# A change to a kernel

A Trainium2 kernel in raw Bass. Each change is traced through the code before it is run; then its result is given, and at the end why.

## The inputs

From the reference program:

~~~python
D_MODEL = 2048
BATCH = 1
SEQ = 256
DEPTH = 1
GRID_W = 64
CTX_LEN = 256
MIX_W = D_MODEL
GDN_W = MIX_W // 2
HYENA_W = MIX_W - GDN_W
GDN_HEADS = 8
GDN_HEAD_DIM = GDN_W // GDN_HEADS
GDN_CONV = 5
GDN_CHUNK = 64
HYENA_CONV = 3
HYENA_EMB = 33
HYENA_FILTER_W = 64
HYENA_DECAY_TARGET = 1e-2
HYENA_FAST_PCT = 0.3
HYENA_SLOW_PCT = 1.5
D_FF = ((8 * D_MODEL // 3 + 255) // 256) * 256
EPS = 1e-6
COL_K = 0
COL_V = COL_K + GDN_W
COL_Q = COL_V + GDN_W
COL_BETA = COL_Q + GDN_W
COL_Z = COL_BETA + 4 * GDN_HEADS
COL_HY = COL_Z + GDN_W
IN_COLS = COL_HY + 3 * HYENA_W
kernel_name = "hybrid_gdn_hyena_prefix_dit_block"
~~~

The reference program's inputs, by name, type and shape:

~~~text
x: float32 [1, 256, 2048]
c: float32 [1, 2048]
ctx: float32 [1, 256, 2048]
c_ctx: float32 [2048]
w_mod: float32 [1, 2048, 12288]
b_mod: float32 [1, 12288]
norm_pre_mix: float32 [1, 2048]
norm_post_mix: float32 [1, 2048]
norm_pre_ffn: float32 [1, 2048]
norm_post_ffn: float32 [1, 2048]
w_in: float32 [1, 2048, 7200]
conv_qkv: float32 [1, 5, 3072]
a_log: float32 [1, 2, 8]
dt_bias: float32 [1, 2, 8]
gdn_norm: float32 [1, 128]
conv_hy: float32 [1, 3, 3072]
conv_hy_b: float32 [1, 3072]
filt_w1: float32 [1, 33, 64]
filt_b1: float32 [1, 64]
filt_freq1: float32 [1, 64]
filt_w2: float32 [1, 64, 64]
filt_b2: float32 [1, 64]
filt_freq2: float32 [1, 64]
filt_w3: float32 [1, 64, 64]
filt_b3: float32 [1, 64]
filt_freq3: float32 [1, 64]
filt_w4: float32 [1, 64, 2048]
hyena_bias: float32 [1, 1024]
w_out: float32 [1, 2048, 2048]
w_gate: float32 [1, 2048, 5632]
w_up: float32 [1, 2048, 5632]
w_down: float32 [1, 5632, 2048]
~~~

## The kernel

This version passes the check below. Parts that the changes do not touch are left out, as marked.

~~~python
from contextlib import ExitStack
import numpy as np
import concourse.bass as bass
from concourse import mybir
F32 = mybir.dt.float32
F32R = mybir.dt.float32r
BF16 = mybir.dt.bfloat16
I32 = mybir.dt.int32
ALU = mybir.AluOpType
ACT = mybir.ActivationFunctionType
P = 128
D = 2048
KT_N = D // P
SEQ = 256
# ... lines 15 to 66 left out
    def at(self, t):
        p = next(p for p in reversed(list(self.phases.values())) if t >= p.base)
        return p, (t - p.base) // p.n, (t - p.base) % p.n
# ... lines 70 to 84 left out
        before = sum(1 for t in range(p.base) if self.raw[t] == s)
# ... lines 86 to 103 left out
    C, S = np.cos(t * w), np.sin(t * w)
# ... lines 105 to 118 left out
def build(nc, A, out):
    ctx = ExitStack()
    with ctx:
        base0 = (nc.sbuf_base + 63) // 64 * 64
        KB = 1024
        def at(name, kb, shape, dt=F32):
            return nc.alloc_sbuf_tensor_at(name, shape, dt, offset=base0 + int(kb * KB))
# ... lines 126 to 137 left out
        tabs = at("tabs", 126, [P, 7, NCHUNK, 2 * HEADS])
        gt = at("g_tok", 123.25, [P, NCHUNK, 2 * HEADS])
        vec = at("vectors", 127.75, [P, 4, KT_N])
        modc = at("mod", 128, [P, 2, 96])
        bmod = at("bmod", 128.75, [P, 96])
        taps = at("taps", 129.125, [P, HEADS, 15])
        hytaps = at("hytaps", 129.625, [P, HEADS, 9])
        hybias = at("hy_biases", 129.90625, [P, HEADS, 3])
        small = at("small", 130, [P, 64])
        cvec = at("c_vec", 130.5, [P, 3, 2 * KT_N])
        hv = [at(f"head_vectors{u}", kb, [P, 7 * NCHUNK * 2]) for u, kb in enumerate((131, 205.0625))]
        gst = at("g_static", 131.25, [P, 2, 2, NCHUNK])
        gtr = at("g_tok_hi_lo", 123.5, [P, 2, NCHUNK, 2 * HEADS], F32R)
        ss = at("sumsq", 131.375, [P, 4, 6])
        ct = at("head_taps", 131.5, [P, 15])
        hct = at("hy_taps", 131.625, [P, 12])
        mct = at("middle_taps", 131.5625, [P, 3])
        hmct = at("hy_middle_taps", 131.6875, [P, 6])
        scal = at("scales", 131.75, [P, 2, 2, KT_N])
        mixf = at("mix_f32", 132, [P, HEADS, SEQ])
        x0 = at("hy_x0", 140, [P, HEADS, SEQ])
        silu = [at("k_silu", 140, [P, 2, SEQ]), at("v_silu", 142, [P, 2, SEQ]), at("q_silu", 144, [P, 1, SEQ])]
        th = at("conv_tanh", 145, [P, 2, SEQ])
        zbuf = at("z_raw", 147, [P, SEQ])
        utok = at("u_tok", 148, [P, 2, HY_CH])
        pre = at("pre_conv", 156, [P, 2, SEQ + 4])
        cx1 = at("hy_x1", 158.0625, [P, SEQ])
        cvh = at("hy_v", 159.0625, [P, SEQ])
        zs = at("z_silu", 160.0625, [P, SEQ])
        G0_ = 161.0625
        qT = at("q_T", G0_, [P, 2, P])
        bA, bM, bY, bDT, bD, bBeta = (at(n, G0_ + 1 + 2 * q, [P, NCHUNK, P])
                                      for q, n in enumerate(("A", "M", "YT", "DT", "D", "beta_rows")))
        ex = at("decay_kq", G0_ + 13, [P, 2, P])
        ktok, vtok, kT, qe = ([at(f"{n}{u}", G0_ + 14 + 8 * u + 2 * q, [P, NCHUNK, P]) for u in range(2)]
                              for q, n in enumerate(("k_tok", "v_tok", "k_T", "qe")))
        bZ = [at(f"Z{d}", G0_ + 30 + 2 * d, [P, NCHUNK, P]) for d in range(2)]
        att, bS, vt = ([at(f"{n}{d}", G0_ + 34 + 2 * q + d, [P, 2, P]) for d in range(2)] for q, n in enumerate(("attn", "S", "v_new")))
        vs = [at(f"v_scaled{d}", G0_ + 40 + 0.5 * d, [P, P]) for d in range(2)]
        oraw = at("o_raw", G0_ + 41, [P, 2, P])
        strict = at("strict_squares", 204.0625, [P, 2, P])
        trir = at("triangles", 205.75, [P, 2, P], F32R)
        bMr, bYr, bDTr, bDr = (at(n, G0_ + 1 + 2 * q, [P, NCHUNK, P], F32R)
                               for q, n in ((1, "g_f_hi"), (2, "g_b_lo"), (3, "g_f_lo"), (4, "g_b_hi")))
        rqe = at("q_scales", 205.3125, [P, 4])
        ssb = at("sumsq_o", 205.375, [P, 4, 2])
        xc = at("xc", 156, [P, KT_N, TOK])
        xsq = [at(f"x_sq{u}", kb, [P, 4, TOK]) for u, kb in enumerate((188, 148))]
        rr = at("rms", 192, [P, 3, TOK])
        rows = at("mod_rows", 198, [P, TOK])
        cpad = at("c_padded", 201.0625, [P, KT_N, 32])
        sel = at("row_select", 203.0625, [P, 2])
        mraw = [at(f"w_mod_raw{s}", kb, [P, TILE]) for s, kb in enumerate((88, 104, 96, 112, 64, 72, 140, 188, 24, 148))]
        mraw_h = [at(f"w_mod_raw_h{j}", kb, [P, TILE]) for j, kb in enumerate((164, 172, 180, 148))]
        MOD_SLOT = [0, 1, 2, 3, 4, 5, 6, 0, 1, 2, 3, 4, 5, 9, 6, 0, 4, 5, 6, 4, 5, 7, 8, 6, 4, 8, 6, 4, 8, 5, 4, 6]
        macc_h = at("w_mod_sum_h", 80, [P, 512])
        mpiece_h = [at(f"w_mod_piece_h{s}", 82 + 2 * s, [P, 512]) for s in range(3)]
        macc_o = at("w_mod_sum_o", 148, [P, 4, 512])
        mtile_o = [at(f"w_mod_tile_o{s}", 188 + 8 * s, [P, TILE]) for s in range(2)]
        macc_d = at("w_mod_sum_d", 22, [P, 512])
        mpiece_d = [at(f"w_mod_piece_d{s}", 24 + 2 * s, [P, 512]) for s in range(4)]
        gb = at("gate_rows", 158.0625, [P, 2, TOK])
        filt = at("filt", 8, [P, 2, 2 * HY_CH])
        dft_f = at("dft_front", 24, [P, 2, 2, SEQ])
        fm = at("filter_mlp", 28, [P, 4, SEQ])
        hb0 = at("hy_bias", 36, [1, HY_CH])
        fw = at("filter_w", 40, [P, 3 * FW + 2 * HY_CH])
        ab = at("taps_sum_diff", 48, [P, 2, 2, HY_CH])
        kri_f = [at(f"k_re_im_front{part}", kb, [P, 2, 4, SEQ]) for part, kb in enumerate((132, 148))]
        win = at("window", 80, [P, 2, HY_CH])
        wrates = at("window_rates", 32, [1, HY_CH])
        fv = at("filter_v", 207.0625, [FW, 8])
        kri = at("k_re_im", 32, [P, KT_N, TOK])[:, :, SEQ:]
        dft = at("dft", 80, [P, 4, 2, SEQ])
        pp = [[at(f"prod{part}{f}", kb, [P, HY_CH]) for f, kb in enumerate(kbs)]
              for part, kbs in enumerate(((162.0625, 166.0625), (170.0625, 179.0625)))]
        hyt = at("hy_products", 175.0625, [P, 2, 2, SEQ])
        mh = at("mix_hi", 0, [P, KT_N, SEQ], F32R)
        ml = at("mix_lo", 16, [P, KT_N, SEQ], F32R)
        xres = at("x_res", 32, [P, KT_N, SEQ])
# ... lines 218 to 223 stand in the diff
        h2h, h2l = h2[:, :, 0], h2[:, :, 1]
        fhi = at("ff_hi", 131.75, [P, FF_T, SEQ], F32R)
        flo = (at("ff_lo_a", 48, [P, 12, SEQ], F32R), at("ff_lo_b", 175.75, [P, 32, SEQ], F32R))
        fs = at("ff_silu", 60, [P, 2, SEQ])
        fa = at("ff_act", 62, [P, 2, SEQ])
        gs = at("ff_gate", 120, [P, 2, SEQ])
        uh = at("ff_up", 122, [P, 2, SEQ])
        scal2 = at("scales2", 131, [P, 3, KT_N])
        dn = at("down_out", 0, [P, 2, D])
        dsq = at("down_sq", 16, [P, 2, 512])
        r3 = at("rms3", 21, [P, 4, 2])
        dss = at("down_sumsq", 21.0625, [P, 4, 2])
        rdiag = at("rms_diagonal", 20, [P, 2, P])
        res = at("result", 48, [P, KT_N, SEQ])
        G = [ctx.enter_context(nc.psum_tensor(f"g{i}", [P, 512], F32)) for i in range(6)]
        O = [ctx.enter_context(nc.psum_tensor(f"o{i}", [P, 512], F32)) for i in range(2)]
        GA = Phase("gates", 1, 1, [2], [1])
        H0, Hf = Phase("head0", 3, 1, [2, 1, 0], [0, 3, 0]), Phase("heads_first", 6, 1, [1, 0] * 3, [1, 0] * 3)
        H = Phase("heads", 12, 3, [1, 0] * 6, [1, 0] * 6, joined=True)
        HT = Phase("heads_tail", 11, 1, [1, 0] * 5 + [1], [1, 0] * 5 + [1])
        W0, W = Phase("out0", 2, 1), Phase("out", 14, 1)
        Fa0 = Phase("ffa0", 4, 1, [2, 0, 1, 2], [0, 2, 1, 0])
        Fa, Fb = Phase("ffa", 4, 5, RAW_OF_4, [1, 0] * 2), Phase("ffb", 4, 16, RAW_OF_4, [1, 0] * 2)
        DN_TILES = FF_T // 4
        DN = Phase("down", 44, 1, split=[1, 0] * 22, loads=[2 if q in (2, 5, 8) else 1 for q in range(DN_TILES)] * 4)
        st = Stream([GA, H0, Hf, H, HT, W0, W, Fa0, Fa, Fb, DN])
        st.plan()
        N_CONST, N_HEAD_CONST = 2, 6
        in_order = lambda a, p, first: (A[a], [first + j for j in range(p.n)], p.n)
        of_heads = lambda h: [7 * (h + 1) + j for j in range(3)] + [7 * h + j for j in range(3, 6)]
        src = {"gates": in_order("w_gates_t", GA, 0), "head0": in_order("w_heads_t", H0, 0),
               "heads_first": (A["w_heads_t"], of_heads(0), 0), "heads": (A["w_heads_t"], of_heads(1) + of_heads(2), 14),
               "heads_tail": (A["w_heads_t"], [7 * HEADS - 4, 7 * HEADS - 3, 7 * HEADS - 2] + [7 * h + 6 for h in range(HEADS)], 0),
               "out0": in_order("w_out_t", W0, 0), "out": in_order("w_out_t", W, 2),
               "ffa0": in_order("w_ff_t", Fa0, 0), "ffa": in_order("w_ff_t", Fa, 4),
               "ffb": in_order("w_ff_t", Fb, 24)}
        DNK = 11
        kri_d = nc.dram_tensor("k_re_im_spilled", (P, KT_N, SEQ), F32, kind="Internal").ap()
        landed = [sem(f"raw_landed{s}") for s in range(RAW_SLOTS)]
        hi_ready, lo_ready, w_used = sem("w_hi_ready"), sem("w_lo_ready"), sem("w_tile_used")
        head_consts_in = sem("head_consts_in")
        c_in, consts_in, res_in, stored = sem("c_in"), sem("consts_in"), sem("res_in"), sem("stored")
        x_in = [sem(f"x_in{j}") for j in range(4)]
        cs_ready, cs_act, xsq_done, xsum_done, xn_done = sem("c_ready"), sem("c_act"), sem("x_squared"), sem("x_summed"), sem("x_normed")
        xsq_used, xsum_rows = sem("x_sq_used"), sem("x_sum_rows")
        mod_landed = [sem(f"mod_landed{s}") for s in range(len(mraw))]
        lev_in, rates_in, rates_pe, win_ready = sem("lev_in"), sem("window_rates_in"), sem("window_rates_spread"), sem("window_ready")
        mod_used, rows_out, rows_t, mod_cols = sem("mod_tile_used"), sem("mod_rows_out"), sem("mod_rows_t"), sem("mod_cols")
        mpiece_landed, mtile_landed, dpiece_landed = ([sem(f"mod_{n}_landed{s}") for s in range(c)]
                                                      for n, c in (("head", 3), ("out", 2), ("down", 4)))
        first_landed, first_used = [sem(f"mod_first_landed{j}") for j in range(4)], sem("mod_first_used")
        mtile_done, macc_used = sem("mod_late_piece_done"), sem("mod_sum_used")
        scal_ready, hx_ready, h_hi, h_lo = sem("scales_ready"), sem("h_ctx_scaled"), sem("h_hi_ready"), sem("h_lo_ready")
        gates_act, gates_dve, gates_t = sem("gates_act"), sem("gates_dve"), sem("gates_pe")
        evac, taps_done, tanh_st, silu_done = sem("head_tile_out"), sem("conv_taps_done"), sem("conv_tanh"), sem("silu_done")
        z_tanh, zs_done, uh_t, uh_out = sem("z_tanh"), sem("z_silu_done"), sem("uh_transposed"), sem("uh_out")
        inv_pe, inv_act, inv_dve = sem("inverse_pe"), sem("inverse_act"), sem("inverse_dve")
        beta_rows, att_done = sem("beta_rows"), sem("attention_done")
        scan_pe, scan_act, scan_dve = ([sem(f"scan_{n}_{m}") for m in "fb"] for n in ("pe", "act", "dve"))
        o_pe, o_act, o_dve = sem("o_pe"), sem("o_act"), sem("o_dve")
        filt_in, filt_in2, fl_pe, fl_act, fl_dve = (sem("filter_mlp_in"), sem("filter_in"), sem("filter_pe"), sem("filter_act"),
                                                    sem("filter_dve"))
        filt_zero = sem("filter_first_back_tap_zero")
        filt_pad, filt_in_w = sem("filter_rows_padded"), sem("filter_inner_weights_in")
        kri_out, kri_in, dft_in = sem("k_re_im_stored"), sem("k_re_im_back"), sem("dft_back")
        hy_u, hy_p, hy_b, hy_y = sem("hyena_transformed"), sem("hyena_products"), sem("hyena_back"), sem("hyena_out")
        y_hi, y_lo, mix_hi, mix_lo = sem("hyena_hi"), sem("hyena_lo"), sem("mix_hi_ready"), sem("mix_lo_ready")
        wo_free, wo_sq, wo_sum, post1 = sem("out_bank_free"), sem("out_sq"), sem("out_sq_used"), sem("res_done")
        r_ln, r_exp, r_done, h2_s = sem("rms2_log_ready"), sem("rms2_first_ready"), sem("rms2_ready"), sem("h2_scaled")
        s2_sq, s2_sum, h2_f, h2_hi, h2_lo = sem("res_sq"), sem("res_sq_used"), sem("h2_f32"), sem("h2_hi"), sem("h2_lo")
        ff_half, ff_gate = sem("ff_half_out"), sem("ff_gate_summed")
        ff_silu, ff_act, ff_hi, ff_lo = sem("ff_silu"), sem("ff_act"), sem("ff_hi"), sem("ff_lo")
        dn_free, dn_sq, dn_y, dn_r = sem("down_banks_free"), sem("down_sq"), sem("down_last_out"), sem("down_rms_ready")
        dn_t, fin = sem("down_turned"), sem("result_ready")
        LV = range(1, 7)
        STEPS = {"ip": ["tok", "dec", "dT", "kT", "qT", "kk", "u"] + [x for l in LV for x in (f"DN{l}", f"Y{l}", f"UT{l}") if x != "DN1"],
                 "ia": ["lf0", "lf1", "vt", "sq", "e1", "e2", "qn", "kT", "qT", "qe"] + [x for l in LV for x in (f"X{l}", f"Y{l}") if x != "X1"],
                 "iv": ["hv", "nr", "kt", "A", "U0", "D1", "ag"] + [x for l in LV for x in (f"M{l}", f"DT{l}", f"D{l}") if x != "D1"] + ["Z"],
                 "sp": ["z0", "s0", "k1", "z1", "s1", "k2", "z2", "s2", "k3", "z3"],
                 "sa": ["vs0", "vs1", "vs2", "vn2", "vn3"],
# ... lines 304 to 349 left out
        IDN, TRI, ONES = sq[:, 0], (sq[:, 1], sq[:, 2]), sq[:, 3]
# ... lines 351 to 409 left out
        def column_sums(pe, n, sums, bank, b0, b1):
            pe.wait_ge(mtile_done, n)
            for b in range(b0, b1):
                last = pe.matmul(bank[:, SEQ + b:SEQ + b + 1], sums[b // 4][:, b % 4 * P:(b % 4 + 1) * P], ONES[:, 0:1],
# ... lines 414 to 594 left out
        def gates_pe(pe, slot):
# ... lines 596 to 600 left out
            elif slot == 3:
# ... lines 602 to 604 left out
                pe.matmul(G[2][:, 0:64], ONES, gt[:, :, :], start=True, stop=True).then_inc(gates_t, 1)
# ... lines 606 to 665 left out
        def _(pe):
# ... lines 667 to 689 left out
                last.then_inc(rows_t, 1)
            def gates_part(k0, k1):
                if k0 == 0:
                    tile_ready(pe, GA, 0, 0)
                for k in range(k0, k1):
                    pe.wait_ge(h_lo, k + 1)
                    last = mm3(pe, G[2][:, :TOK], GA.split[0], k, hh[:, k, :], hl[:, k, :], k == 0, k == KT_N - 1)
                return last
            def squares(j):
                pe.wait_ge(xsq_done, j + 1)
                for kk in range(4):
                    last = pe.matmul(G[0][32 * kk:32 * kk + 32, :], ONES[:, 0:32], xsq[j % 2][:, kk], start=(j == 0), stop=(j == 3))
                last.then_inc(xsq_used, 1)
            def squares_sum():
                pe.wait_ge(xsum_rows, 1)
                pe.matmul(G[2][:, :], ONES, rr[:, 2], start=True, stop=True).then_inc(xsum_done, 1)
            def mlp(l):
                filter_mlp_pe(pe, l)
            def taps_(s0, s1):
                for s in range(s0, s1):
                    filter_taps_pe(pe, s)
            def spectrum(n):
                filter_dft_pe(pe, n // 2, n % 2)
            def first_chunk(j):
                pe.wait_ge(first_landed[j], 16)
                for kk in range(4):
                    last = pe.matmul(G[5][32 * kk:32 * kk + 32, :], cpad[:, 4 * j + kk], mraw_h[j][:, kk * 512:(kk + 1) * 512],
                                     start=(j == 0), stop=(j == 3))
                last.then_inc(first_used, 1)
            def spin(n):
                for _ in range(n):
                    pe.matmul(G[5][:, :], ONES, sqt[:, 0:4 * P], start=True, stop=True)
            def rates():
                pe.wait_ge(rates_in, 16)
                for n in range(2):
                    last = pe.matmul(G[1 + n][:, :], ONES[0:1, :], wrates[:, n * 512:(n + 1) * 512], start=True, stop=True)
                last.then_inc(rates_pe, 1)
            def spectra(n0, n1):
                for n in range(n0, n1):
                    spectrum(n)
            def k_part(k0, k1):
                head_piece(pe, H0, 0, 0, "k", k0, k1)
            def v_part(k0, k1):
                head_piece(pe, H0, 0, 1, "v", k0, k1)
            def q_part(k0, k1):
                head_piece(pe, H0, 0, 2, "q", k0, k1)
            pe.wait_ge(c_in, 32)
            rates()
            mlp(0)
            mlp(1)
            pe.wait_ge(cs_ready, 1)
            chunk(0, lambda: (squares(0), squares(1), mlp(2)), lambda: (squares(2), spin(2), taps_(0, 3)),
                  lambda: (squares(3), squares_sum(), taps_(3, 8)))
            chunk(1)
            chunk(2, lambda: spectra(0, 2), lambda: spectra(2, 3), lambda: spectra(3, 5), lambda: spectra(5, 7))
            chunk(3, lambda: spectra(7, 8), lambda: spectra(8, 10), lambda: spectra(10, 11), lambda: spectra(11, 13))
            chunk(4, lambda: spectra(13, 15), lambda: spectra(15, 16), lambda: gates_part(0, 2), lambda: gates_part(2, 4))
            chunk(5, lambda: k_part(0, 2), lambda: k_part(2, 4), lambda: gates_part(4, 6), lambda: gates_part(6, 8))
            chunk(6, lambda: k_part(4, 6), lambda: k_part(6, 8), lambda: gates_part(8, 10), lambda: gates_part(10, 12))
            chunk(7, lambda: k_part(8, 10), lambda: k_part(10, 12), lambda: v_part(0, 2))
            rows_to_columns(7)
            v_part(2, 8)
            gates_part(12, KT_N).then_inc(w_used, 1)
            k_part(12, KT_N)
            v_part(8, KT_N)
            first_chunk(0)
            gates_pe(pe, 1)
            q_part(0, 4)
            first_chunk(1)
            gates_pe(pe, 3)
            q_part(4, 8)
            first_chunk(2)
            q_part(8, 12)
            first_chunk(3)
            q_part(12, KT_N)
            head_pe(pe, Hf, 0, 0, 0, 0)
            for i in range(H.iters):
                head_pe(pe, H, i, 0, 2 * i + 1, 1)
                head_pe(pe, H, i, 6, 2 * i + 2, 0)
            tail_pe(pe)
            def out_tile(j):
                tile_ready(pe, W, 0, j)
                pe.wait_ge(wo_free, j + 3)
# ... lines 773 to 788 stand in the diff
            column_sums(pe, HEAD_PIECES + 16, sums, G[2], 0, 8)
            keep_warm(18)
            column_sums(pe, HEAD_PIECES + 32, sums, G[2], 8, 16).then_inc(macc_used, 1)
            keep_warm(12)
            pe.wait_ge(post1, 1)
            keep_warm(4)
            for k in range(KT_N):
                pe.wait_ge(s2_sq, k // 4 + 1 if k < 12 else k - 8)
                pe.matmul(G[3][:, :SEQ], ONES, xsq2[:, k % 8], start=(k == 0), stop=(k == KT_N - 1)).then_inc(s2_sum, 1)
                if k in (3, 7):
                    keep_warm(3)
            keep_warm(8)
            pe.wait_ge(r_done, 2)
            keep_warm(6)
            def ff_tiles(p, i, m0, j0=0):
                for j in range(j0, 4):
                    tile_ready(pe, p, i, j)
                    b = (O[0], O[1], G[2], G[3])[j]
                    pe.wait_ge(ff_act, m0 + 2 * i + j // 2 + 1)
                    for k in range(KT_N):
                        last = mm_pair(pe, b, p.split[j], k, h2[:, k], h2h[:, k], k == 0, k == KT_N - 1)
                    last.then_inc(w_used, 1)
            tile_ready(pe, Fa0, 0, 1)
            pe.wait_ge(ff_act, 1)
            for k in range(KT_N):
                pe.wait_ge(h2_lo, k + 1)
                for j in range(2):
                    last = mm_pair(pe, O[j], Fa0.split[j], k, h2[:, k], h2h[:, k], k == 0, k == KT_N - 1)
                    if k == KT_N - 1:
                        last.then_inc(w_used, 1)
            ff_tiles(Fa0, 0, 0, 2)
            with pe.Fori(0, Fa.iters) as i:
                ff_tiles(Fa, i, 2)
            with pe.Fori(0, Fb.iters) as i:
                ff_tiles(Fb, i, 12)
            for i in range(DN.iters):
                for j in range(DN.n):
                    n, q = DN_GROUP(i, j)
                    tile_ready(pe, DN, i, j)
                    if q == 0 and n < 2:
                        pe.wait_ge(ff_act, FF_T + n + 1)
                    elif q == 0:
                        pe.wait_ge(dn_free, n - 1)
                    if n == 0 and q in (0, DN_TILES - 1):
                        pe.wait_ge(ff_lo, FF_T - 4 if q == 0 else FF_T)
                    for kk in range(4):
                        k = 4 * q + kk
                        lo = flo[0][:, k] if k < 12 else flo[1][:, k - 12]
                        for t in range(2):
                            rows_ = slice(t * P, (t + 1) * P)
                            last = mm_tokens(pe, DN_BANKS[n % 2][t], DN.split[j], kk, fhi[:, k, rows_], lo[:, rows_],
                                             k == 0, k == FF_T - 1)
                    last.then_inc(w_used, 1)
                    if q == DN_TILES - 2:
                        mod_column_sum(pe, HEAD_PIECES + 48 + 16 * n, [macc_d], G[4])
            pe.wait_ge(dn_r, 2)
            pe.wait_ge(dn_y, 2)
            for m, b in enumerate(TURN_BANKS):
                for k in (2 * m, 2 * m + 1):
                    for t in range(2):
                        last = pe.matmul(b[:, (k % 2) * SEQ + t * P:(k % 2) * SEQ + (t + 1) * P], dn[:, t, k * P:(k + 1) * P],
                                         rdiag[:, t], start=True, stop=True)
                last.then_inc(dn_t, 1)
        def inverse_act(act, h, u, step):
            if step[:2] == "lf":
                d = int(step[2])
                w_iv(act, h, "hv")
                w_ip(act, h - 1, "UT6")
                for part, g in enumerate(((bMr, bDTr), (bDr, bYr))[d]):
                    for c in range(NCHUNK):
                        last = act.activation(g[:, c], strict[:, d], ACT.Copy, scale=gst[:, part, d, c:c + 1])
            elif step == "be":
                w_iv(act, h - 1, "A")
                for c in range(NCHUNK):
                    last = act.activation(bBeta[:, c], TRI[1], ACT.Identity, scale=hvv[u][:, BETA_GAP, c, 0:1],
                                          bias=hvv[u][:, BETA, c, 1:2])
                last.then_inc(beta_rows, 1)
                return
            elif step == "vt":
                w_ip(act, h, "tok")
# ... lines 869 to 928 left out
        def _(act):
# ... lines 930 to 1151 left out
            def out_act(p, j, m):
                refill(act, split_hi, p, 0, j)
                act.copy(ot[:, m], O[j % 2][:, :SEQ])
                if m >= 2:
                    act.wait_ge(wo_sum, m - 1)
                act.activation(osq[:, j % 2], O[j % 2][:, :SEQ], ACT.Square).then_inc(wo_sq, 1)
# ... lines 1158 to 1163 left out
            def out_last(j):
                m = KT_N - 2 + j
                tile_done(act, W, 0, W.n - 2 + j)
                act.wait_ge(wo_sum, m - 1)
                act.activation(osq[:, j], O[j][:, :SEQ], ACT.Square).then_inc(wo_sq, 1)
                act.copy(ot[:, m], O[j][:, :SEQ])
                act.sem_inc(wo_free, 1)
                if j == 1:
                    root_guess(wo_sum, G[0])
                refill(act, split_hi, W, 0, W.n - 2 + j)
                if j == 1:
                    act.wait_ge(r_done, 1)
                    act.activation(r2[:, 2, 0:1], ONES[:, 0:1], ACT.Ln)
# ... lines 1177 to 1187 left out
            for j in range(W.n - 2):
                out_act(W, j, j + 2)
            act.activation(r2[:, 0, 0:1], ONES[:, 0:1], ACT.Ln)
# ... lines 1191 to 1206 left out
            act.activation(fs[:, 0, 0:1], ONES[:, 0:1], ACT.Silu)
# ... lines 1208 to 1240 left out
        mulv, addv, subv = ALU.mult, ALU.add, ALU.subtract
        def conv(e, dst, pre, taps_of, n):
            w = dst.shape[-1]
            for t in range(n):
                if t != n // 2:
                    if t:
                        e.drain()
                    last = e.scalar_tensor_tensor(out=dst, in0=pre[..., t:t + w], scalar=taps_of(t), in1=dst, op0=mulv, op1=addv)
            return last
        def mod_piece(v, k, raw_, acc):
            c = cvec[:, 2, 2 * k:2 * k + 1]
            if k:
                last = v.scalar_tensor_tensor(out=acc, in0=raw_, scalar=c, in1=acc, op0=mulv, op1=addv)
# ... lines 1254 to 1274 left out
        def modulation(v, n, chunks, count, bank):
            v.wait_ge(macc_used, count)
            w = 4 * chunks
            v.tensor_tensor(modc[:, 0, bass.ds(4 * n + 32, w)], bank[:, SEQ:SEQ + w], bmod[:, bass.ds(4 * n + 32, w)], addv)
        def inverse_dve(v, h, u, step):
# ... lines 1280 to 1286 left out
            elif step == "nr":
                w_ia(v, h, "sq")
                v.tensor_scalar(ss[:, 1], ss[:, 0], 0.25, EPS, mulv, addv)
# ... lines 1290 to 1343 left out
        def scan_dve_(v, h, u, step):
            if step == "nb":
                v.wait_ge(o_act, h + 1)
                v.tensor_scalar(ssb[:, 1, 0:2], ssb[:, 3, 0:2], 1.0 / HD, EPS, mulv, addv)
# ... lines 1348 to 1373 left out
            for d in BOTH:
                c = ORDER[d][n]
                if step[0] == "S":
# ... lines 1377 to 1379 left out
                    else:
                        last = v.scalar_tensor_tensor(out=bS[d][:, (n + 1) % 2], in0=bS[d][:, n % 2],
                                                      scalar=hvv[u][:, E_LAST, c, d:d + 1], in1=F[d][:, at_chunk(2)],
                                                      op0=mulv, op1=addv)
                else:
                    w_sp(v, d, h, f"k{n}")
                    last = v.scalar_tensor_tensor(out=vt[d][:, 0], in0=F[d][:, at_chunk(1)],
                                                  scalar=hvv[u][:, NEG_BETA_EG, c, d:d + 1], in1=vt[d][:, 0], op0=mulv, op1=addv)
                last.then_inc(scan_dve[d], 1)
        def filter_mlp_dve(v, l):
            v.wait_ge(fl_pe, l + 1)
            v.tensor_scalar(fm[0:FW, 1], G[3][0:FW, 0:SEQ], fv[:, 2 * l:2 * l + 1], fv[:, 2 * l + 1:2 * l + 2], addv, mulv)
            v.drain()
            v.tensor_scalar(fm[0:FW, 2], fm[0:FW, 1], 1 / (2 * np.pi), 12582912.0, mulv, addv)
            v.drain()
            v.tensor_scalar(fm[0:FW, 2], fm[0:FW, 2], 12582912.0, None, subv)
            for c in TWO_PI:
                v.drain()
                v.scalar_tensor_tensor(out=fm[0:FW, 1], in0=fm[0:FW, 2], scalar=-c, in1=fm[0:FW, 1], op0=mulv, op1=addv)
# ... lines 1399 to 1407 left out
        def filter_sums_dve(v):
            v.drain()
            v.tensor_tensor(filt[0:1, 0, 0:HY_CH], filt[0:1, 0, 0:HY_CH], hb0[:], addv)
            v.wait_ge(filt_zero, 1)
            v.drain()
            for t in range(2):
                v.tensor_tensor(ab[:, 0, t], filt[:, t, 0:HY_CH], filt[:, t, HY_CH:], addv)
# ... lines 1415 to 1417 left out
        def _(v):
# ... lines 1419 to 1421 left out
            v.scalar_tensor_tensor(out=cvec[:, 2], in0=cvec[:, 1], scalar=1.0, in1=cvec[:, 0], op0=addv, op1=mulv)
            v.tensor_tensor(sel[:], IDN[:, 0:2], IDN[:, 32:34], addv)
# ... lines 1424 to 1428 left out
            v.tensor_tensor(sel[:], sel[:], IDN[:, 64:66], addv)
            v.drain()
            v.tensor_tensor(sel[:], sel[:], IDN[:, 96:98], addv)
            v.tensor_copy(cpad[:, :, 0:2], cvec[:, 2].rearrange("p (k q) -> p k q", q=2)).then_inc(cs_ready, 1)
            def mod_columns(m):
                c0 = 4 * (m // 2) + 16 * (m % 2)
                v.wait_ge(rows_t, m + 1)
                v.tensor_tensor(modc[:, :, c0:c0 + 4], G[1][:, 0:8].rearrange("p (b q) -> p q b", q=2),
                                bmod[:, c0:c0 + 4].unsqueeze(1).broadcast_to([P, 2, 4]), addv).then_inc(mod_cols, 1)
            def h_scales(i):
                v.drain()
                for s_ in range(2):
                    last = v.scalar_tensor_tensor(out=scal[:, s_, 0, 4 * i:4 * i + 4], in0=modc[:, s_, 16 + 4 * i:20 + 4 * i],
                                                  scalar=1.0, in1=vec[:, 0, 4 * i:4 * i + 4], op0=addv, op1=mulv)
                last.then_inc(scal_ready, 1)
                v.drain()
                for k in range(4 * i, 4 * i + 4):
                    v.tensor_scalar(xc[:, k, SEQ:TOK], xc[:, k, SEQ:TOK], scal[:, 1, 0, k:k + 1], modc[:, 1, k:k + 1],
                                    mulv, addv).then_inc(hx_ready, 1)
# ... lines 1448 to 1459 left out
            v.tensor_scalar(rr[:, 1], G[2][:, :], 1.0 / D, EPS, mulv, addv)
# ... lines 1461 to 1492 left out
            v.tensor_scalar(gb[0:16, 0], gb[0:16, 0], 0.5, 0.5, mulv, addv)
            v.scalar_tensor_tensor(out=gb[32:48, 1], in0=gb[32:48, 0], scalar=0.0, in1=gb[32:48, 1], op0=ALU.max, op1=addv)
# ... lines 1495 to 1510 left out
            def conv_silu(h, t):
                v.wait_ge(tanh_st, 3 * h + (t + 1))
                n = silu[t].shape[1]
                v.scalar_tensor_tensor(out=silu[t][:], in0=th[:, 0:n], scalar=1.0, in1=silu[t][:],
                                       op0=addv, op1=mulv).then_inc(silu_done, 1)
            def z_silu(h):
                v.wait_ge(z_tanh, h + 1)
                v.scalar_tensor_tensor(out=zs[:], in0=zs[:], scalar=1.0, in1=zbuf[:], op0=addv, op1=mulv).then_inc(zs_done, 1)
# ... lines 1519 to 1557 left out
            def head_dve(p, i, j0, g, u):
# ... lines 1559 to 1586 left out
                        scan_dve_(v, g - 1, 1 - u, step)
                def pc(k0, k1):
                    head_pieces(v, 0 if p is Hf else i + 1 - u, u, k0, k1)
                def mod():
                    modulation(v, g + 5, 1, g + 1, F[1])
                def late_row():
                    if p is Hf:
                        v.wait_ge(rows_t, 9)
                        v.tensor_tensor(modc[:, 0, 48:52], F[1][:, 0:8:2], bmod[:, 48:52], addv)
                inv("hv"); pc(0, 1); scan("v0"); pc(1, 3); late_row(); rp(); scan("S0"); pc(3, 4); scan("v1"); pc(4, 5); scan("w1"); pc(5, 6)
                inv("nr"); scan("S1"); pc(6, 7); inv("kt"); inv("bb"); scan("v2"); pc(7, 9); scan("w2"); cc(); pc(9, 10); inv("A")
                scan("v3"); inv("U0"); pc(10, 11); inv("D1"); inv("ag"); scan("S2"); inv("M1"); pc(11, 12); inv("DT1"); scan("w3")
                cv(0); inv("M2"); inv("DT2"); re(0); inv("D2"); scan("nb"); inv("M3"); inv("DT3"); re(1); at_(); inv("D3")
                inv("M4"); cv(1); inv("DT4"); re(2); cv(2); inv("D4"); sm(0); pc(12, 13); inv("M5"); inv("DT5"); re(3); pc(13, 14)
                inv("D5"); sm(1); inv("M6"); pc(14, 15); inv("DT6"); pc(15, 16); cv(4); re(4); inv("D6"); sm(2); scan("mix")
                cv(5); mod(); zm(); inv("Z")
                v.drain()
            def tail_dve():
                g, u = HEADS - 1, 1
                def re(t):
                    refill(v, split_lo, HT, 0, t)
                def cv(t):
                    if t == 1:
                        conv_hy(HT, 0, t, cx1[:], lambda q: hytaps[:, g, q:q + 1])
                    elif t == 2:
                        conv_hy(HT, 0, t, cvh[:], lambda q: hytaps[:, g, 3 + q:4 + q], cx1[:])
                    else:
                        conv_hy(HT, 0, t, x0[:, t - 3], lambda q: hytaps[:, t - 3, 6 + q:7 + q])
                def zm():
                    z_silu(g)
                def at_():
                    attention_dve(v, g)
                def inv(step):
                    inverse_dve(v, g, u, step)
                def scan(step):
                    scan_dve_(v, g - 1, 1 - u, step)
                def scan2(step):
                    scan_dve_(v, g, u, step)
                def hp(q):
                    c, f = q // 2, q % 2
                    b, part = chunks_of((X, Y)[f], 2), slice(c * SEQ, (c + 1) * SEQ)
                    if q == 0:
                        v.wait_ge(kri_in, 16)
                    v.wait_ge(hy_u, q + 1)
                    for n in range(2):
                        v.tensor_tensor(hyt[:, n], b, mid(kri[:, 8 * n + 4 * f + c], 2), mulv)
                    v.drain()
                    v.tensor_tensor(pp[0][f][:, part], hyt[:, 0, 0], hyt[:, 1, 1], addv)
                    v.tensor_tensor(pp[1][f][:, part], hyt[:, 1, 0], hyt[:, 0, 1], subv).then_inc(hy_p, 1)
                    v.drain()
                def hy(c):
                    v.drain()
                    v.wait_ge(hy_b, c + 1)
                    v.tensor_tensor(x0[:, 2 * c:2 * c + 2], chunks_of(Z, 2), x0[:, 2 * c:2 * c + 2], mulv).then_inc(hy_y, 1)
                def yl(c):
                    v.wait_ge(y_hi, c + 1)
                    k = 8 + 2 * c
                    v.tensor_tensor(ml[:, k:k + 2], x0[:, 2 * c:2 * c + 2], mh[:, k:k + 2].bitcast(F32), subv).then_inc(y_lo, 1)
                def ml_(h0, h1):
                    v.wait_ge(mix_hi, 1 if h0 == 0 else 2)
                    v.tensor_tensor(ml[:, h0:h1], mixf[:, h0:h1], mh[:, h0:h1].bitcast(F32), subv).then_inc(mix_lo, 1)
                v.wait_ge(w_used, st.tile(HT, 0, 0))
                split_lo(v, HT, 0, 1)
                inv("hv"); scan("v0"); scan("S0"); scan("v1"); scan("w1"); scan("v2"); scan("S1"); scan("w2"); inv("nr")
                scan("S2"); inv("kt"); inv("bb"); scan("v3"); scan("w3"); re(0); inv("A"); inv("U0"); inv("D1"); re(1); inv("ag")
                inv("M1"); inv("DT1"); scan("nb"); inv("M2"); inv("DT2"); inv("D2"); cv(1); inv("M3"); re(2)
                inv("DT3"); inv("D3"); scan("mix"); inv("M4"); cv(2); inv("DT4"); inv("D4"); re(3); zm(); inv("M5")
                inv("DT5"); inv("D5"); cv(3); inv("M6"); at_(); inv("DT6"); inv("D6"); re(4); inv("Z"); scan2("v0"); hp(0)
                scan2("v1"); scan2("S0"); cv(4); scan2("w1"); hp(1); scan2("v2"); re(5); scan2("S1"); cv(5); hp(2)
                scan2("w2"); hy(0); re(6); hp(3); hp(4); scan2("S2"); cv(6); scan2("v3"); re(7); scan2("w3"); hp(5); cv(7)
                hp(6); hp(7); re(8); cv(8); scan2("nb"); hy(1); cv(9); re(9); yl(0); yl(1); hy(2); scan2("mix"); ml_(0, 7)
                cv(10); hy(3); ml_(7, 8); yl(2); yl(3); re(10)
                v.drain()
            v.drain()
            first_dve()
            head_dve(Hf, 0, 0, 0, 0)
            v.wait_ge(kri_out, 32)
            for i in range(H.iters):
                head_dve(H, i, 0, 2 * i + 1, 1)
                head_dve(H, i, 6, 2 * i + 2, 0)
# ... lines 1667 to 1672 stand in the diff
            def split_half(s):
                p, i, j = third_ff
                v.wait_ge(hi_ready, st.tile(p, i, j) + 1)
                half = slice(s * TILE // 2, (s + 1) * TILE // 2)
                return v.tensor_tensor(wlo[p.split[j]][:, half], raw[p.raw[j]][:, half],
                                       whi[p.split[j]][:, half].bitcast(F32), subv)
            def row_rms(sums, n, meanwhile=None):
                v.wait_ge(r_ln, n)
                v.tensor_scalar(r2[:, 1], sums[:, :SEQ], 1.0 / D, EPS, mulv, addv)
                if meanwhile:
                    meanwhile()
                v.drain()
                v.wait_ge(r_exp, n)
                return newton_step(v, r2[:, 0], r2[:, 1], r2[:, 2])
            tile_done(v, W, 0, W.n - 2)
            split_lo(v, *first_ff)
            row_rms(G[0], 1).then_inc(r_done, 1)
            out_pieces(v, 15, 16)
            for k0 in range(0, KT_N, 4):
                v.tensor_tensor(ot[:, k0:k0 + 4], ot[:, k0:k0 + 4], mid(r2[:, 0], 4), mulv)
            modulation(v, 0, 4, HEADS, G[2])
            v.drain()
            v.tensor_tensor(scal2[:, 0], modc[:, 0, 32:48], vec[:, 1], mulv)
            v.scalar_tensor_tensor(out=scal2[:, 1], in0=modc[:, 0, 64:80], scalar=1.0, in1=vec[:, 2], op0=addv, op1=mulv)
            v.wait_ge(res_in, 16)
            v.drain()
            for k in range(KT_N):
                v.scalar_tensor_tensor(out=xres[:, k], in0=ot[:, k], scalar=scal2[:, 0, k:k + 1], in1=xres[:, k],
                                       op0=mulv, op1=addv).then_inc(post1, 1)
            split_lo(v, *second_ff)
            row_rms(G[3], 2, lambda: split_half(0)).then_inc(r_done, 1)
            v.drain()
            def h2_rms(k0, k1):
                v.wait_ge(h2_s, k0 // 4 + 1)
                v.tensor_tensor(h2f[:, k0:k1], h2f[:, k0:k1], mid(r2[:, 0], k1 - k0), mulv).then_inc(h2_f, k1 - k0)
            def h2_rest(k0, k1):
                for k in range(k0, k1):
                    v.wait_ge(h2_hi, k + 1)
                    v.scalar_tensor_tensor(out=h2l[:, k], in0=h2f[:, k], scalar=modc[:, 0, 48 + k:49 + k],
                                           in1=h2h[:, k].bitcast(F32), op0=addv, op1=subv).then_inc(h2_lo, 1)
            h2_rms(0, 2)
            h2_rms(2, 4)
            h2_rest(0, 2)
            h2_rms(4, 8)
            h2_rest(2, 6)
            h2_rms(8, 12)
            h2_rest(6, 10)
            h2_rms(12, 16)
            split_half(1).then_inc(lo_ready, 1)
            h2_rest(10, 16)
            v.drain()
            def ff_dve(p, i, m0, lo, l0):
                for u in range(2):
                    m = m0 + 2 * i + u
                    gate, up = ((O[0], O[1]), (G[2], G[3]))[u]
                    v.wait_ge(ff_half, 2 * m + 1)
                    v.tensor_tensor(gs[:, u], gate[:, :SEQ], gs[:, u], addv).then_inc(ff_gate, 1)
                    refill(v, split_lo, p, i, 2 * u)
                    v.wait_ge(ff_half, 2 * m + 2)
                    v.tensor_tensor(uh[:, u], up[:, :SEQ], uh[:, u], addv)
                    refill(v, split_lo, p, i, 2 * u + 1)
                    v.drain()
                    v.wait_ge(ff_silu, m + 1)
                    v.tensor_tensor(fa[:, u], uh[:, u], fs[:, u], mulv).then_inc(ff_act, 1)
                    v.wait_ge(ff_hi, m + 1)
                    v.tensor_tensor(lo[:, bass.ds(m - l0, 1), :], fa[:, u:u + 1], fhi[:, bass.ds(m, 1), :].bitcast(F32),
                                    subv).then_inc(ff_lo, 1)
            ff_dve(Fa0, 0, 0, flo[0], 0)
            with v.Fori(0, Fa.iters) as i:
                ff_dve(Fa, i, 2, flo[0], 0)
            with v.Fori(0, Fb.iters - 1) as i:
                ff_dve(Fb, i, 12, flo[1], 12)
            ff_dve(Fb, Fb.iters - 1, 12, flo[1], 12)
            for i in range(DN.iters):
                for j in range(DN.n):
                    n, q = DN_GROUP(i, j)
                    refill(v, split_lo, DN, i, j)
                    if q < 9:
                        down_pieces(v, n, *((2 * q, 2 * q + 2) if q < 7 else (q + 7, q + 8)))
                    if q == DN_TILES - 2:
                        v.drain()
                        modulation(v, 12 + n, 1, HEADS + 1 + n, G[4])
                    if n == 3 and q == DN_TILES - 2:
                        v.wait_ge(dn_sq, 6)
                        v.tensor_tensor(r3[:, 0], dss[:, 0], dss[:, 1], addv)
                        v.drain()
                        v.tensor_tensor(scal2[:, 2], modc[:, 0, 80:96], vec[:, 3], mulv)
                        v.tensor_tensor(r3[:, 0], r3[:, 0], dss[:, 2], addv)
                        v.drain()
                        v.tensor_scalar(r3[:, 3], r3[:, 0], 1.0 / D, EPS, mulv, addv)
# ... lines 1763 to 1766 left out
            v.scalar_tensor_tensor(out=r3[:, 1], in0=dss[:, 3], scalar=1.0 / D, in1=r3[:, 3], op0=mulv, op1=addv)
# ... lines 1768 to 1771 left out
            for m, b in enumerate(TURN_BANKS):
                v.wait_ge(dn_t, m + 1)
                for k in (2 * m, 2 * m + 1):
                    v.scalar_tensor_tensor(out=res[:, k], in0=b[:, (k % 2) * SEQ:(k % 2 + 1) * SEQ], scalar=scal2[:, 2, k:k + 1],
                                           in1=xres[:, k], op0=mulv, op1=addv).then_inc(fin, 1)
# ... lines 1777 to 1828 left out
        def _(sp):
# ... lines 1830 to 1848 left out
            def stream(p):
                if p.iters <= 2:
                    for i in range(p.iters):
                        for j in range(p.n):
# ... lines 1853 to 1858 left out
                            if p is W and j == 2:
# ... lines 1860 to 1910 left out
            stream(W)
            j = W.n - 1
            sp.wait_ge(landed[W.raw[j]], st.landed(W, 0, j))
# ... lines 1914 to 1979 left out
~~~

## The check

Each version is built for the chip and then run in the instruction-level simulator with its race detector on. The run must end, and the outputs must be finite and agree with the reference within bounds. A version can fail by a data race, a semaphore race, a deadlock, NaN or inf, wrong values, a read of memory that it has not written, or a refusal by the build. The simulator fills memory that was never written with NaN and refuses most reads of bytes that still belong to an earlier tile. The race detector takes semaphore waits and drains, with what follows from them, as order. Queue order serves between TensorE's matmuls and transposes, except in the row-tile case below; on another engine it does not order a compute instruction's write after an earlier compute instruction's read, whatever the distance. It also counts as data races, when nothing orders them, two engines on one PSUM bank and 32-partition quadrant, reads included; two matmuls from different row tiles of one tiling mode into one bank and quadrant; and two Pool instructions in which different Q7 cores both read or both write the same 16 partitions, the cores being counted from each operand's start partition. A wait on an engine's compute instruction covers its earlier compute instructions. Most reads of SBUF or PSUM bytes last written under another tensor's name are refused, padding included.

## Change 1, to the kernel above

~~~diff
--- before.py
+++ after.py
@@ -218,6 +218,7 @@
         ot = at("proj_out", 48, [P, KT_N, SEQ])
         r2 = at("rms2", 164, [P, 3, SEQ])
         osq = at("o_sq", 167, [P, 2, SEQ])
+        osum = at("o_sq_sum", 169, [P, SEQ])
         xsq2 = at("x_res_sq", 140, [P, 8, SEQ])
         h2f = at("h2_unshifted", 170, [P, KT_N, SEQ])
         h2 = at("h2_hi_lo", 0, [P, KT_N, 2, SEQ], F32R)
@@ -773,16 +774,18 @@
                 for k in range(KT_N):
                     last = mm3(pe, O[j % 2][:, :SEQ], W.split[j], k, mh[:, k], ml[:, k], k == 0, k == KT_N - 1)
                 last.then_inc(w_used, 1)
-                sum_squares(j + 1, (j + 1) % 2, False)
             def sum_squares(m, u, first, last=False):
                 pe.wait_ge(wo_sq, m + 1)
                 pe.matmul(G[0][:, :SEQ], ONES, osq[:, u], start=first, stop=last).then_inc(wo_sum, 1)
             def keep_warm(n):
                 for _ in range(n):
                     pe.matmul(G[5][:, 0:P], ONES, IDN, start=True, stop=True)
-            sum_squares(0, 0, True)
             for j in range(W.n):
+                if j == W.n - 1:
+                    pe.wait_ge(wo_sum, KT_N - 2)
+                    pe.matmul(G[0][:, :SEQ], ONES, osum[:], start=True, stop=False)
                 out_tile(j)
+            sum_squares(KT_N - 2, 0, False)
             sums = [macc_o[:, n] for n in range(4)]
             keep_warm(2)
             sum_squares(KT_N - 1, 1, False, True)
@@ -1667,6 +1670,11 @@
             tail_dve()
             for n in range(KT_N - 2):
                 refill(v, split_lo, *((W0, 0, n) if n < 2 else (W, 0, n - 2)))
+                v.wait_ge(wo_sq, n + 1)
+                if n:
+                    v.tensor_tensor(osum[:], osum[:], osq[:, n % 2], addv).then_inc(wo_sum, 1)
+                else:
+                    v.tensor_copy(osum[:], osq[:, 0]).then_inc(wo_sum, 1)
                 out_pieces(v, n + 1 if n else 0, n + 2)
             first_ff, second_ff = st.refill(W, 0, W.n - 2)
             third_ff, = st.refill(W, 0, W.n - 1)
~~~

### Trace

1. Hunks in order.
 - Hunk 1: new `osum`, SBUF [P, SEQ] F32 at 169 KB.
 - Hunk 2: PE drops `sum_squares` for m = 0..13. Before `out_tile(13)` it waits `wo_sum` 14 and multiplies `osum` into G[0] with start=True. It keeps m = 14 and 15.
 - Hunk 3: the Vector loop n = 0..13 waits `wo_sq` n+1, copies or adds `osq[:, n % 2]` into `osum`, and increments `wo_sum`.

2. Placement. 256 F32 are 1 KB, so `osum` is 169..170. `osq` is 167..169 and `h2f` starts at 170, so both only touch it. Older owners include `prod01` (166.0625..170.0625) and `DT` (168.0625..170.0625). Could PE still be reading `prod01`? `tail_dve` runs `hy(3)`, which waits `hy_b` 4, the last inverse transform, before the loop starts. `ff_hi` reaches these bytes at about m = 37, long after PE has read `osum`. The first write is a full `tensor_copy`, so no stale-name read arises.

3. Count of `wo_sum`. Vector gives 1..14; PE gives 15 (m = 14) and 16 (m = 15). Before, PE gave all 16, so the total seen by `root_guess(wo_sum, G[0])` is unchanged. Could increments mix? PE's own increments follow its wait for 14, so every Vector increment is in first, and each threshold has one meaning.

4. Reuse of `osq`. ACT at m waits `wo_sum` m-1. At m = 2 it waits 1, which is update 0, the reader of osq[0]. At m = 8 it waits 7, which is update 6. In `out_last`, m = 14 waits 13 (update 12, osq[0]) and m = 15 waits 14 (update 13, osq[1]). PE then reads each after `wo_sq` 15 and 16. Ordered.

5. Cycle hunt. Update n needs square n, which needs tile n and update n-2. PE at j = 13 (tile 15) needs update 13, hence square 13 and tile 13 (j = 11), already issued. Vector's `refill` at n = 13 needs `w_used` of tile 13, also done. Update 13 also follows `out_pieces(13, 14)`, whose loads are in left-out lines; nothing printed ties them to tile 15. No cycle is visible.

6. Removed PE waits. Previously, before `out_tile(j)`, PE had waited `wo_sq` j+1, which proved square j done on O[j%2], the bank tile j+2 overwrites. Does anything replace it? `pe.wait_ge(wo_free, j + 3)` stays. With two increments for initially free banks, j+3 means `out_act` 0..j. The increment is not in the printed part of `out_act`; `out_last` puts it after both PSUM reads. Under the check a wait covers earlier instructions of that engine, so an increment after the square closes this, though its line is left out.

7. G[0]. One start=True matmul over `osum`, then m = 14 with start=False, then m = 15 with stop. The group opens later than before, after a stronger wait, and nothing printed writes G[0] between. `keep_warm` uses G[5] and `column_sums` G[2]. The sum is osq 0..13 plus 14 plus 15, so values agree to fp32 rounding.

8. The Vector chain. Update n reads and rewrites `osum` left by update n-1. The Trainium skill's Vector engine page says the automatic pipeline flush does not make a same-engine read-after-write safe. The diff adds no drain. Is update n-1 covered by `wo_sq` n+1? Square n waited only for `wo_sum` n-1, which is update n-2, so no. `refill` waits on weight tiles, which do not cover update n-1 either.

9. What lies between is `out_pieces(v, n + 1 if n else 0, n + 2)`, at least one piece each trip. Its body is left out. `mod_piece` reads and rewrites one accumulator, and `macc_o` holds 4 × 512 = 2048 columns, apparently a whole tile. At n = 0, pieces 0 and 1 run back to back, and with two `mtile_o` slots the landing waits cover at most piece k-2. The passing code therefore needs some order between neighbouring pieces; the visible idiom is `v.drain()`, as in `conv`. Such a drain falls between updates n-1 and n. A self-wait on the piece semaphore would leave update n-1 open if it counted only pieces issued before that update.

10. Operands are legal: F32 SBUF, all 128 partitions, same start quadrant. Weighing: space, counts, banks and values close. The riskiest access is the in-place `osum` add, closed by the ordering inside `out_pieces`, most likely a drain. The forecast is a pass, with a data race on `osum` as the main alternative.

Verdict before the run: it passes the check (chance of passing: 69 in 100).

### Result

The version failed with a data race.

~~~text
PsumBankConflict: PSUM bank conflict (core 0): PE WRITE(o0) and the earlier Activation READ(o0) both use PSUM bank 6, partitions 0-31, and nothing orders them: the earlier instruction is Activation instruction #799 and engine PE is only synchronized with Activation instructions through #797.
Prior Instruction I-9299 : ACT Activation out=[dt.float32@o_sq_188_set:[[512, 128], [1, 256]]] in=[dt.float32@o0_set:[[512, 128], [1, 256]], 0, 1, 0] func=ActivationFunctionType.Square  update:S[out_sq]++1
Current Instruction I-5315 :  PE Matmult wait:S[out_bank_free]>=3 out=[dt.float32@o0_set:[[512, 128], [1, 256]]] in=[dt.float32r@mix_hi_183_set:[[4096, 128], [1, 256]], dt.float32r@w_hi0_54_set:[[2048, 128], [1, 128]]] start_tensor_calc=True stop_tensor_calc=False tile_size=(128, 128) tile_position=(0, 0) 
~~~

## Trying a fix

Step 6 asks the right question and closes it wrongly. The message has PE's write of o0, waiting only `out_bank_free` >= 3, so `out_tile(0)`, against Activation's Square #799, the square of tile 0 in `out_act`. At that wait PE is ordered only through #797, so the left-out third increment of `wo_free` likely does not signal the square's completion. Before the change, `sum_squares(j, ...)` made PE wait `wo_sq` j+1 ahead of `out_tile(j)`; hunk 2 deleted `sum_squares(0, 0, True)` and the call inside `out_tile`. Tile j+2 reuses `O[j % 2]`, last read by square j. A repair must give PE `wo_sq` >= j+1 before that tile's first matmul. Putting it beside the `wo_free` wait covers both banks and every j; only j = 13 already has it through `wo_sum` 14.

~~~diff
--- before.py
+++ after.py
@@ -772,4 +772,5 @@
                 tile_ready(pe, W, 0, j)
                 pe.wait_ge(wo_free, j + 3)
+                pe.wait_ge(wo_sq, j + 1)
                 for k in range(KT_N):
                     last = mm3(pe, O[j % 2][:, :SEQ], W.split[j], k, mh[:, k], ml[:, k], k == 0, k == KT_N - 1)
~~~

Square j increments `wo_sq` on completion, so count j+1 orders both Activation reads of `O[j % 2]` before tile j+2. No cycle arises: square j needs tile j, already issued, and `wo_sum` j-1, which is Vector update j-2. No count or space changes. The remaining risk is hidden behind the first fault: the in-place add into `osum` relies on a drain that is likely, but not printed, in `out_pieces`. A pass is more likely than not. Chance of passing: 82 in 100.

The patched version passed the check.

The pass confirms that square j's `wo_sq` count orders PE's write to `O[j % 2]`; the patched version was not run on a chip. The patch cures the fault. PE again waits for each square before `out_tile(j)`, which the reuse of the bank requires, and the removed PE sums of squares stay removed; the wait at j = 13 is redundant. The try's "must" is too strong: any order that puts square j before the tile's first write serves, such as a `wo_free` increment attached to a drain behind the square. No other place to mend shows. Two guesses at left-out lines stay open: the form of `out_act`'s `wo_free` increment, and a drain in `out_pieces`.

## Why change 1 failed

By the Trainium skill's PSUM page, an increment on a sequencer-only instruction does not signal that earlier engine instructions have completed; one attached to the engine instruction does. Before the change, the removed waits rested on the latter kind. On a chip (not run), overlapping PE and Activation accesses to one bank and quadrant raise `PSUM_COLLISION` and can return wrong data, so the missing order is a real hazard.

The trace in hindsight. Step 6 found the place, then closed it with "an increment after the square closes this". It took the `wo_free` increment as completion of the square, though its line is left out. The printed code argued against that: in `out_act` the copy carries no increment and the square carries only `wo_sq`, and in `out_last` the `wo_free` increment is the standalone `act.sem_inc(wo_free, 1)`.

Step 10's claim that banks close falls with step 6. Steps 8 and 9 treated the in-place `osum` chain as the main risk and supposed a drain in `out_pieces`. The patched version keeps that chain unchanged and passed, so it held no race under the check; which instruction orders it is not printed.

To carry over. When a change removes a consumer's semaphore wait, check whether that wait also protected other memory, here the reuse of the PSUM bank that the signalling engine reads. A remaining wait replaces it only if its increment proves that the last read has completed, as one attached to that engine instruction or to a drain behind it does; under the check, one attached to a later compute instruction of the same engine serves too. A standalone `sem_inc` behind the read, with no drain or covering wait between them, should not be taken as such proof.
